# A change to a kernel

A Trainium2 kernel in raw Bass. Each change is traced through the code before it is run; then its result is given, and at the end why.

## The inputs

From the reference program:

~~~python
D_MODEL = 1024
BATCH = 1
SEQ = 512
DEPTH = 2
CHUNK = 64
CONV_W = 4
BR_W = 512
N_BRANCH = 3
DN_HEADS = 4
DN_DK = 128
DN_DV = 128
LRU_W = BR_W
LRU_BLOCKS = 8
LRU_BLK = LRU_W // LRU_BLOCKS
LRU_C = 8.0
LA_HEADS = 8
LA_HD = 64
LA_PAST = 8
LA_BAND = (LA_PAST + 1) * CHUNK
REL_CLIP = 128
MEM_LEN = 256
XA_HEADS = 4
XA_HD = D_MODEL // XA_HEADS
D_FF = 2816
ALPHA = (2 * DEPTH) ** 0.25
BETA = (8 * DEPTH) ** -0.25
LN_EPS = 1e-5
NORM_EPS = 1e-6
NEG_INF = -1e30
SPLITS = (DN_HEADS * DN_DK, DN_HEADS * DN_DK, DN_HEADS * DN_DV, DN_HEADS * DN_DV,
          DN_HEADS, DN_HEADS, LRU_W, LRU_W, LA_HEADS * LA_HD, LA_HEADS * LA_HD,
          LA_HEADS * LA_HD, N_BRANCH * D_MODEL)
N_IN = sum(SPLITS)
kernel_name = "hybrid_deltanet_rglru_chunkattn_deepnorm"
~~~

The reference program's inputs, by name, type and shape:

~~~text
x: float32 [1, 512, 1024]
mem: float32 [1, 256, 1024]
ln_g: float32 [2, 4, 1024]
ln_b: float32 [2, 4, 1024]
ffn_w12: float32 [2, 2, 1024, 5632]
ffn_w3: float32 [2, 2, 2816, 1024]
mix_w_in: float32 [2, 1024, 7688]
dn_conv_w: float32 [2, 4, 1536]
dn_a_log: float32 [2, 4]
dn_dt_bias: float32 [2, 4]
dn_norm_w: float32 [2, 128]
lru_conv_w: float32 [2, 4, 512]
lru_conv_b: float32 [2, 512]
lru_gate_w: float32 [2, 2, 8, 64, 64]
lru_gate_b: float32 [2, 2, 512]
lru_lambda: float32 [2, 512]
la_rel_bias: float32 [2, 8, 257]
w_branch: float32 [2, 3, 512, 1024]
mix_w_out: float32 [2, 1024, 1024]
xa_wq: float32 [2, 1024, 1024]
xa_wkv: float32 [2, 1024, 2048]
xa_wo: float32 [2, 1024, 1024]
~~~

## The kernel

This version passes the check below. Parts that the changes do not touch are left out, as marked.

~~~python
from contextlib import ExitStack, contextmanager
import numpy as np
import concourse.bass as bass
from concourse import mybir
F32 = mybir.dt.float32
F32R = mybir.dt.float32r
ALU = mybir.AluOpType
ACT = mybir.ActivationFunctionType
AX = mybir.AxisListType
P = 128
DEPTH = 2
SEQ = 512
DM = 1024
KD = DM // P
FF = 2816
KF = FF // P
BRW = 512
KB = BRW // P
NBR = 3
HA = 8
HDA = 64
# ... lines 22 to 26 left out
REL = 128
ALPHA = (2 * DEPTH) ** 0.25
LN_EPS = 1e-5
# ... lines 30 to 36 stand in the diff
PHASES = [("ffn_up0", 2 * KF, 2 * KF), ("ffn_down0", KD, 3 * KD), ("att_qk", 2 * KB, 2 * KB),
          ("att_v", CH, CH), ("lru_x", KB, KB), ("lru_g", KB, KB), ("mixer", 16 * HN, 13 * HN), ("mix_out", KD, KD), ("mem_k", KD, KD), ("mem_v", 4, KD),
          ("x_q", KD, KD), ("x_out", KD, KD), ("ffn_up1", 2 * KF, 2 * KF), ("ffn_down1", KD, 3 * KD)]
# ... lines 40 to 45 left out
def mixer_tiles():
    tiles, unit = [], 0
    def add(kind, a, b, at=0, ends=True):
# ... lines 49 to 61 left out
    for d in range(0, KD, 2):
        add("gate", 0, d)
        add("gate", 0, d + 1)
        add("up", 0, d, 0, ends=False)
        add("up", 0, d + 1, KB)
    return tiles
MIXER = mixer_tiles()
# ... lines 69 to 82 stand in the diff
FREE_D, FREE_A = {}, {}
_d = _a = 0
for _name, _tiles, _units in PHASES:
# ... lines 86 to 89 left out
P_LNG, P_LNB = 0, 4 * KD
# ... lines 91 to 99 left out
C_ID, C_CAUSAL, C_FLIP, C_LEVEL = 0, P, 2 * P, 3 * P
# ... lines 101 to 103 left out
        self.sem, self.per_layer, self.start = handle, per_layer, start
    def at(self, layer, n):
        return layer * self.per_layer + (self.start + n)
class StepSignal:
    def __init__(self, handle, steps, rounds):
        self.sem, self.steps, self.rounds, self.next = handle, steps, rounds, 0
    def after(self, layer, rnd, step):
        n = len(self.steps)
        return layer * (n * self.rounds) + rnd * n + (self.steps.index(step) + 1)
    def done(self, ins, step):
        assert self.steps[self.next % len(self.steps)] == step, (step, self.steps[self.next % len(self.steps)])
        self.next += 1
        return ins.then_inc(self.sem, 1)
class Chain:
    def __init__(self, eng, handle):
        self.eng, self.sem, self.base, self.n = eng, handle, 0, 0
    def link(self, ins):
        self.n += 1
        ins.then_inc(self.sem, 1)
        self.eng.wait_ge(self.sem, self.base + self.n)
    @contextmanager
    def loop(self, count, links):
        with self.eng.Fori(0, count) as i:
            base, n = self.base, self.n
            self.base = base + i * links
# ... lines 129 to 146 stand in the diff
           + [f"h{p}" for p in range(KB)] + [f"{x}{p}" for p in range(KB) for x in ("g_arg", "y", "y_lo")])
def trunk(nc, xT, memT, stream, par_d, ba_w_d, gate_w_d, table_d, const_d, ext_d, outT):
    with ExitStack() as ctx:
        def sem(name):
            return ctx.enter_context(nc.semaphore(name))
        def sb(name, shape, dt=F32, scope=ctx):
            return scope.enter_context(nc.sbuf_tensor(name, shape, dt))
# ... lines 154 to 157 left out
        wh = sb("wh", [P, SLOTS, UNIT], F32R)
        wl = sb("wl", [P, SLOTS, UNIT], F32R)
        const = sb("const", [P, CONST])
        par = sb("par", [P, PAR])
        tmp = [sb(f"tmp{n}", [P, SEQ]) for n in range(4)]
        y_sum = sb("y_sum", [P, SEQ])
# ... lines 164 to 170 stand in the diff
        warm = sb("warm", [P, 1])
        with ExitStack() as ffn:
            hh = sb("hh", [P, KF, SEQ], F32R, ffn)
            hl = sb("hl", [P, KF, SEQ], F32R, ffn)
        with ExitStack() as mix:
# ... lines 176 to 181 left out
            with ExitStack() as att:
# ... lines 183 to 185 left out
                bias = sb("bias", [P, HA, 2 * P], F32, att)
# ... lines 187 to 199 left out
            with ExitStack() as dn:
                yah = sb("yah", [P, KB, SEQ], F32R, dn)
                yal = sb("yal", [P, KB, SEQ], F32R, dn)
                with ExitStack() as heads:
                    dt_ = sb("decay", [P, CH, P], F32, heads)
                    mt = sb("mt", [P, CH, P], F32, heads)
                    qk = sb("qk", [P, CH, P], F32, heads)
                    kg = sb("kg", [P, CH, P], F32, heads)
                    kd = sb("kd", [P, CH, P], F32, heads)
                    vk = sb("vk", [P, CH, P], F32, heads)
                    dx = sb("dx", [P, 3, SEQ], F32, heads)
                    dz = sb("dz", [P, 2, SEQ], F32, heads)
                    dc = sb("dc", [P, 3, SEQ], F32, heads)
# ... lines 213 to 233 left out
        os_, tt = eg, dt_
        ident = const[:, C_ID:C_ID + P]
# ... lines 236 to 243 left out
        unit_loaded = [sem(f"unit_loaded{s}") for s in range(SLOTS)]
        hi_step, unit_split, unit_begun = sem("hi_step"), sem("unit_split"), sem("unit_begun")
        consts_set, waited_apart = sem("consts_set"), sem("waited_apart")
# ... lines 247 to 267 left out
        lru_act, lru_dve = StepSignal(sem("lru_act"), LRU_ACT, 1), StepSignal(sem("lru_dve"), LRU_DVE, 1)
# ... lines 269 to 273 left out
        dn_pe, dn_act, dn_dve = (StepSignal(sem(n), steps, HN) for n, steps in (("dn_pe", DN_PE), ("dn_act", DN_ACT), ("dn_dve", DN_DVE)))
# ... lines 275 to 281 left out
        dve_step, act_step = sem("dve_step"), sem("act_step")
        acc = ctx.enter_context(nc.psum_tensor("acc", [P, 4, SEQ], F32))
        aux = ctx.enter_context(nc.psum_tensor("aux", [P, 4, SEQ], F32))
        B4, B5, B6, B7 = (aux[:, n, :] for n in range(4))
        def x_sc(n):
            return tmp[(n % 4) // 2][:, (n % 2) * MEM:(n % 2 + 1) * MEM]
        def tiles(bank):
            bank = bank[:, :]
# ... lines 290 to 296 left out
        def _(sp):
# ... lines 298 to 300 left out
            with sp.Fori(1, ROUNDS) as i:
                for s in range(SLOTS):
                    sp.wait_ge(unit_split, i * SLOTS + (s - SLOTS + 1))
                    sp.dma_start(raw[:, s, :], stream[i * SLOTS + s]).then_inc(unit_loaded[s], 16)
# ... lines 305 to 307 left out
        @block.gpsimd
        def _(pool):
# ... lines 310 to 322 stand in the diff
                pool.tensor_tensor(wl[:, s, :], raw[:, s, :], wh[:, s, :].bitcast(F32), ALU.subtract).then_inc(unit_split, 1)
            for s in range(SLOTS):
                pool.wait_ge(unit_loaded[s], 16)
                split(0, s)
            with pool.Fori(1, ROUNDS) as i:
                for s in range(SLOTS):
                    pool.wait_ge(unit_loaded[s], i * 16 + 16)
                    wait_apart(pool, unit_begun, i * SLOTS + (s - SLOTS + 2))
                    split(i, s)
        @block.tensor
        def _(pe):
            def mm(out, w, x, start=True, stop=True):
                return pe.matmul(out, w, x, start=start, stop=stop, skip_group_check=True)
# ... lines 336 to 343 left out
            def unit(out, s, k_tiles, at, rhs, start, stop, ready=None, begins=True):
                for n, k in enumerate(k_tiles):
                    if ready is not None:
                        ready(k)
                    c = slice((at + n) * P, (at + n + 1) * P)
                    last = three(out, wh[:, s, c], wl[:, s, c], *rhs(k), start and n == 0,
                                 stop and n == len(k_tiles) - 1, begins=begins and n == 0)
                return last
            def of_x(k):
# ... lines 353 to 358 left out
            def simple_tile(l, name, n, ready=None, cols=slice(0, SEQ), rhs=of_x, i=0):
                free_bank(l, name, i * 4 + (n - 3))
                unit_here(l, i * 4 + (UNIT0[name] + n))
                unit(acc[:, n % 4, cols], n % SLOTS, range(KD), 0, rhs, True, True, ready).then_inc(acc_ready.sem, 1)
            def first_four(l, name, norm):
                free_bank(l, name, 0)
                ready = x_ready(l, norm)
                for k in range(KD):
                    ready(k)
                    for n in range(4):
# ... lines 369 to 371 left out
                        last = three(acc[:, n, :], wh[:, n, c], wl[:, n, c], *of_x(k), k == 0, k == KD - 1,
                                     begins=k == (KD - 1 if n else 0))
                        if k == KD - 1:
                            last.then_inc(acc_ready.sem, 1)
            def out_projection(l, name, norm, tile):
# ... lines 377 to 383 left out
                mm(B5, mean_w[:, :], sq_sum[:, :]).then_inc(sums_ready.sem, 1)
# ... lines 385 to 389 left out
            def ffn(l, which, norm):
                up, down = f"ffn_up{which}", f"ffn_down{which}"
# ... lines 392 to 397 left out
                def tile(i, n):
                    parts = [range(0, 8), range(8, 16), range(16, KF)]
# ... lines 400 to 405 left out
            def attention(l):
# ... lines 407 to 433 left out
                for m in range(4):
                    mm(aux[:, m, :], flip, bias[:, 2 * m:2 * m + 2, :]).then_inc(bias_flipped.sem, 1)
# ... lines 436 to 451 left out
                def values(h):
                    bank = acc[HDA * (h % 2):HDA * (h % 2) + HDA, (h // 2) % 2, :]
                    pe.wait_ge(turned_out.sem, turned_out.at(l, CH * (h + 1)))
                    if h % 2 == 0 and h >= 4:
                        pe.wait_ge(yc_lo.sem, yc_lo.at(l, h // 2 - 1))
                    for j in range(CH):
                        last = mm(bank[:, j * P:SEQ], av[:, j, h * HDA:(h + 1) * HDA], pt[:, j, j * P:SEQ],
                                  j == 0, j == CH - 1)
                    last.then_inc(att_out.sem, 1)
                score(0)
                score(1)
                for n in range(HA * CH):
# ... lines 464 to 466 left out
                    if n % CH == CH - 1:
                        values(n // CH)
                pe.wait_ge(yc_lo.sem, yc_lo.at(l, KB))
            def rg_lru(l):
                for n in range(KB):
                    simple_tile(l, "lru_x", n)
# ... lines 473 to 479 stand in the diff
                    if p >= 2:
                        pe.wait_ge(lru_act.sem, lru_act.after(l, 0, f"i{p - 2}"))
                    for g in range(2):
                        mm(aux[:, 2 * (p % 2) + g, :], gate_w[:, g, p, :], lc[:, p, :]).then_inc(lru_gates.sem, 1)
                fill(l, FILL_LRU)
                pe.wait_ge(lru_act.sem, lru_act.after(l, 0, "i3"))
            def ba_product(l):
                pe.wait_ge(mix_par_loaded[1], l * 16 + 16)
# ... lines 488 to 505 stand in the diff
                            pe.wait_ge(freed_d.sem, freed_d.at(l, FREE_D["mixer"] + MIXER_D[t - 4]))
                        else:
                            pe.wait_ge(freed_a.sem, freed_a.at(l, FREE_A["mixer"] + MIXER_A[t - 4]))
# ... lines 509 to 522 stand in the diff
                    def dve(step):
                        pe.wait_ge(dn_dve.sem, dn_dve.after(l, h, step))
# ... lines 525 to 549 stand in the diff
                            dve("decay_min")
                        for n in range(2):
                            c = 2 * m + n
                            tok = slice(c * P, (c + 1) * P)
                            for part in (1, 0):
# ... lines 555 to 557 left out
                    fill(l, FILL["inv0_turned"])
                    dve("t0")
                    act("kg")
                    dve("kd")
                    for c in range(CH):
# ... lines 563 to 568 stand in the diff
                            dve(f"n{s - 1}")
# ... lines 570 to 576 stand in the diff
                            dve("qk")
                        for c in range(CH):
                            last = mm(tiles(B6)[:, c, :], tiles(tmp[2])[:, c, :], tt[:, c, :])
                        done(last, f"qt{s}")
                        if s < LEVELS - 1:
# ... lines 582 to 587 stand in the diff
                    done(last, "w")
                    act("w")
                    dve("q_dec")
                    for c in range(CH):
                        fill(l, FILL.get(f"v{c}", 0))
# ... lines 593 to 601 left out
                        if c:
                            mm(o, state[:, :], dc[:, 0, c * P:(c + 1) * P], True, False)
                        done(mm(o, vn[:, :], qk[:, c, :], c == 0, True), f"o{c}")
                        if c < CH - 1:
# ... lines 606 to 617 stand in the diff
            def of_y(k):
                if k < KB:
                    return yah[:, k, :], yal[:, k, :]
# ... lines 621 to 641 left out
            def cross_attention(l):
# ... lines 643 to 660 left out
                def values(h):
                    pe.wait_ge(x_turned_out.sem, x_turned_out.at(l, CH * (h + 1)))
                    for m in range(2):
                        if h:
                            pe.wait_ge(xo_lo.sem, xo_lo.at(l, 2 * h + m - 1))
                        for j in range(KM):
                            f = slice((2 * h + m) * P, (2 * h + m + 1) * P)
                            last = mm(acc[:, 2 + m, :], xv[:, j, f], tmp[2 + j][:, :], j == 0, j == KM - 1)
                        last.then_inc(x_att_out.sem, 1)
                score(0)
                score(1)
                for n in range(HX * CH):
                    turn(n)
                    if n + 2 < HX * CH:
                        score(n + 2)
                    if n % CH == CH - 1:
# ... lines 677 to 683 stand in the diff
                attention(l)
                rg_lru(l)
                delta(l)
                merge(l)
                wait_apart(pe, freed_a.sem, freed_a.at(l, FREE_A["mixer"] + MIXER_A[-1]))
# ... lines 689 to 701 left out
        def _(act):
            chain = Chain(act, act_step)
            def fn(out, in_, func, **kw):
                return act.activation(out, in_, func, **kw)
            def tile_ready(l, name, n):
                act.wait_ge(acc_ready.sem, acc_ready.at(l, TILE0[name] + 1) + n)
            def ffn_inner(l, which):
                up = f"ffn_up{which}"
                with act.Fori(0, KF // 2) as i:
                    for m in range(2):
                        tile_ready(l, up, i * 4 + 2 * m)
                        act.wait_ge(freed_d.sem, freed_d.at(l, FREE_D[up] + 2 * m) + i * 4)
                        fn(tmp[0][:, :], acc[:, 2 * m, :], ACT.Tanh, scale=0.5).then_inc(silu_th.sem, 1)
                        act.wait_ge(freed_d.sem, freed_d.at(l, FREE_D[up] + 2 * m + 2) + i * 4)
# ... lines 716 to 723 left out
            def layer_norm(l, norm):
                act.wait_ge(variance.sem, variance.at(l, norm + 1))
                fn(tmp[0][:, :], tmp[3][:, :], ACT.Sqrt, bias=eps_0[:, :]).then_inc(deviation.sem, 1)
                act.wait_ge(par_loaded, l * 16 + 16)
                for d in range(KD):
                    act.wait_ge(centred.sem, centred.at(l, norm * KD + d + 1))
                    c = norm * KD + d
                    fn(xf[:, d, :], xf[:, d, :], ACT.Identity, scale=par[:, P_LNG + c:P_LNG + c + 1],
                       bias=par[:, P_LNB + c:P_LNB + c + 1]).then_inc(affine.sem, 1)
                    act.wait_ge(affine.sem, affine.at(l, norm * KD + d + 1))
                    fn(xh[:, d, :], xf[:, d, :], ACT.Copy).then_inc(x_hi.sem, 1)
            def attention(l):
                for n in range(2 * KB):
                    tile_ready(l, "att_qk", n)
                    dst, scale = (aq[:, n, :], HDA ** -0.5) if n < KB else (ak[:, n - KB, :], 1.0)
                    fn(dst, acc[:, n % 4, :], ACT.Copy, scale=scale).then_inc(freed_a.sem, 1)
# ... lines 740 to 755 left out
                for n in range(HA * CH):
# ... lines 757 to 759 left out
                    fn(s, s, ACT.Exp, bias=neg_max[:, n:n + 1], accum_out=row_sum[:, n:n + 1]).then_inc(exps.sem, 1)
# ... lines 761 to 766 left out
            def rg_lru(l):
                def dve(step):
                    act.wait_ge(lru_dve.sem, lru_dve.after(l, 0, step))
                def own(step):
                    act.wait_ge(lru_act.sem, lru_act.after(l, 0, step))
# ... lines 772 to 781 left out
                fn(lam[:, 2, :], lam[:, 1, :], ACT.Exp, scale=-1.0).then_inc(lam_exp.sem, 1)
                act.wait_ge(lam_ready.sem, lam_ready.at(l, 1))
                for p in range(KB):
                    mixer_tile(l, p)
                    for g, dst in enumerate((lr, li)):
                        act.wait_ge(lru_gates.sem, lru_gates.at(l, 2 * p + g + 1))
                        done(fn(dst[:, p, :], aux[:, 2 * (p % 2) + g, :], ACT.Tanh, scale=0.5,
                                bias=lam[:, 6 + g, p:p + 1]), f"{'ri'[g]}{p}")
                    own(f"r{p}")
                    done(fn(lx[:, p, :], lr[:, p, :], ACT.Exp, scale=lam[:, 4, p:p + 1], bias=lam[:, 4, p:p + 1]), f"a{p}")
                    done(fn(lr[:, p, :], lr[:, p, :], ACT.Tanh, scale=lam[:, 5, p:p + 1], bias=lam[:, 5, p:p + 1]), f"s{p}")
# ... lines 793 to 799 stand in the diff
                    done(fn(tmp[0][:, :], lg[:, p, :], ACT.Square), f"g_sq{p}")
                    dve(f"g_arg{p}")
                    done(fn(tmp[1][:, :], tmp[0][:, :], ACT.Tanh, scale=GELU_IN), f"g_th{p}")
                    dve(f"y{p}")
                    done(fn(ych[:, p, :], tmp[2][:, :], ACT.Copy), f"y_hi{p}")
            def delta_rows(l):
# ... lines 806 to 808 left out
                fn(rows[32:32 + HN, :], B7[32:32 + HN, :], ACT.Tanh, scale=0.5).then_inc(beta_th.sem, 1)
            def mixer_tile(l, t):
                kind, a, b = MIXER[t][:3]
                tile_ready(l, "mixer", t)
                if kind == "proj":
                    if a:
                        act.wait_ge(dn_dve.sem, dn_dve.after(l, a - 1, "conv2"))
# ... lines 816 to 823 left out
                elif a == 0 or b:
                    act.wait_ge(freed_d.sem, freed_d.at(l, FREE_D["mixer"] + MIXER_D[INDEX["up", 1, b - 1 if a else KD - 1]]))
# ... lines 826 to 832 stand in the diff
            def delta(l):
                act.wait_ge(cols_exp.sem, cols_exp.at(l, 1))
                for h in range(HN):
                    def dve(step):
                        act.wait_ge(dn_dve.sem, dn_dve.after(l, h, step))
                    def pe_(step):
# ... lines 839 to 856 stand in the diff
                    done(fn(hc[:, 1, :], hc[:, 1, :], ACT.Exp), "kd_exp")
                    done(fn(hc[:, 0, :], hc[:, 0, :], ACT.Exp), "last_exp")
                    pe_("k_turned")
                    for c in range(CH):
                        last = fn(kg[:, c, :], tiles(B4)[:, c, :], ACT.Identity, scale=cols[:, 2, c, h:h + 1],
                                  bias=eps_0[:, :])
                    done(last, "kg")
                    pe_("v_turned")
                    done(fn(vk[:, :, :], tiles(B6), ACT.Copy, scale=0.5), "vk")
                    pe_("inv0_turned")
                    done(fn(tmp[0][:, :], B4, ACT.Copy), "inv0")
                    for s in range(1, LEVELS):
                        pe_(f"p{s}")
                        done(fn(tmp[2][:, :], B4, ACT.Copy), f"p{s}")
                    pe_("w")
                    done(fn(tmp[2][:, :], B4, ACT.Copy, scale=-1.0), "w")
                    pe_(f"o{CH - 1}")
# ... lines 874 to 882 stand in the diff
                def split(d):
# ... lines 884 to 890 stand in the diff
                split(KD - 2)
                split(KD - 1)
# ... lines 893 to 902 left out
            def cross_attention(l):
                with act.Fori(0, 2) as i:
                    for n in range(4):
                        tile_ready(l, "x_q", i * 4 + n)
                        fn(xq[:, i * 4 + n, :], acc[:, n, :], ACT.Copy, scale=(DM // HX) ** -0.5).then_inc(freed_a.sem, 1)
# ... lines 908 to 965 left out
        def _(dve):
            chain = Chain(dve, dve_step)
            link = chain.link
            tt_, ts_, stt_ = dve.tensor_tensor, dve.tensor_scalar, dve.scalar_tensor_tensor
# ... lines 970 to 973 left out
            def ffn_inner(l, which):
                up = f"ffn_up{which}"
                with dve.Fori(0, KF // 2) as i:
                    for m in range(2):
                        j = i * 2 + m
                        dve.wait_ge(silu_th.sem, silu_th.at(l, which * KF + 1) + j)
                        stt_(tmp[1][:, :], tmp[0][:, :], 1.0, acc[:, 2 * m, :], ALU.add, ALU.mult).then_inc(freed_d.sem, 1)
                        dve.wait_ge(freed_d.sem, freed_d.at(l, FREE_D[up] + 2 * m + 1) + i * 4)
                        tile_ready(l, up, i * 4 + (2 * m + 1))
                        tt_(tmp[2][:, :], tmp[1][:, :], acc[:, 2 * m + 1, :], ALU.mult).then_inc(freed_d.sem, 1)
                        dve.wait_ge(inner_hi.sem, inner_hi.at(l, which * KF + 1) + j)
                        low(hl[:, j, :], tmp[2][:, :], hh[:, j, :]).then_inc(inner_lo.sem, 1)
            def out_projection(l, name, norm, factor, parts=False):
# ... lines 987 to 989 left out
                with dve.Fori(0, KD // 4) as i:
                    for n in range(4):
                        d = i * 4 + n
                        if parts:
                            tt_(xf[:, d, :], xh[:, d, :].bitcast(F32), xl[:, d, :].bitcast(F32), ALU.add).then_inc(x_whole.sem, 1)
                            dve.wait_ge(x_whole.sem, x_whole.at(l, 1) + d)
                        tile_ready(l, name, d)
                        stt_(xf[:, d, :], acc[:, n, :], factor, xf[:, d, :], ALU.mult, ALU.add).then_inc(freed_d.sem, 1)
                        dve.wait_ge(freed_d.sem, freed_d.at(l, FREE_D[name] + 1) + d)
                        wait_apart(dve, y_added.sem, y_added.at(l, norm * KD) + d)
                        tt_(y_sum[:, :], y_sum[:, :], xf[:, d, :], ALU.add).then_inc(y_added.sem, 1)
                        dve.wait_ge(y_sq.sem, y_sq.at(l, norm * KD + 1) + d)
                        wait_apart(dve, sq_added.sem, sq_added.at(l, norm * KD) + d)
                        tt_(sq_sum[:, :], sq_sum[:, :], tmp[3][:, :], ALU.add).then_inc(sq_added.sem, 1)
            def layer_norm(l, norm):
# ... lines 1005 to 1015 left out
                for d in range(KD):
                    link(tt_(xf[:, d, :], xf[:, d, :], tmp[0][:, :], ALU.mult))
                    tt_(xf[:, d, :], xf[:, d, :], tmp[1][:, :], ALU.subtract).then_inc(centred.sem, 1)
# ... lines 1019 to 1032 left out
            def attention(l):
                dve.wait_ge(mix_par_loaded[2], l * 16 + 16)
                dve.tensor_copy(ext[:, 0:P - 1], ext[:, P - 1:P].broadcast_to([HA, P - 1])).then_inc(ext_padded.sem, 1)
                delta_rows(l)
                for m in range(4):
                    dve.wait_ge(bias_flipped.sem, bias_flipped.at(l, 4))
                    dve.tensor_copy(bias[:, 2 * m:2 * m + 2, :], aux[:, m, :].rearrange("p (h k) -> p h k", h=2)).then_inc(bias_copied.sem, 1)
                dve.wait_ge(bias_copied.sem, bias_copied.at(l, 4))
                dve.memset(bias[0:P // 2, :, 3 * P // 2:2 * P], NEG).then_inc(bias_masked.sem, 1)
# ... lines 1042 to 1050 left out
                for n in range(HA * CH):
                    h, i = divmod(n, CH)
                    bank = aux[:, n % 2, :]
# ... lines 1054 to 1060 left out
                    tt_(sc[:, i, near], bank[:, near], bias[:, h, (0 if i else P):2 * P], ALU.add).then_inc(biased.sem, 1)
# ... lines 1062 to 1081 left out
            def rg_lru(l):
                def act_(step):
                    dve.wait_ge(lru_act.sem, lru_act.after(l, 0, step))
                done = lru_dve.done
                def own(step):
                    dve.wait_ge(lru_dve.sem, lru_dve.after(l, 0, step))
# ... lines 1088 to 1090 left out
                tt_(lam[:, 1, :], lam[:, 0, :], lam_p, ALU.max).then_inc(lam_arg.sem, 1)
# ... lines 1092 to 1121 left out
            def delta_rows(l):
# ... lines 1123 to 1127 left out
                tt_(tmp[0][r, :], tmp[0][r, :], row_f, ALU.max).then_inc(row_arg.sem, 1)
# ... lines 1129 to 1140 left out
                dve.tensor_copy(cols[:, 0, :, :], tiles(B6)[:, :, 0:HN]).then_inc(cols_ready.sem, 1)
            drained = [KB]
            def mixer_tile(l, t):
                r, d = MIXER[t][1:3]
                g = INDEX["gate", r, d]
                dve.wait_ge(freed_a.sem, freed_a.at(l, FREE_A["mixer"] + MIXER_A[g]))
                tile_ready(l, "mixer", t)
                gate = gt[:, r - 1 if r else d % 2, :]
                freed = freed_d.at(l, FREE_D["mixer"] + MIXER_D[t])
                if r == 1:
                    stt_(xf[:, d, :], gate, 1.0, acc[:, t % 4, :], ALU.add, ALU.mult).then_inc(freed_d.sem, 1)
                    return
                stt_(gate, gate, 1.0, acc[:, t % 4, :], ALU.add, ALU.mult).then_inc(freed_d.sem, 1)
                dve.wait_ge(freed_d.sem, freed)
                if r == 0:
# ... lines 1156 to 1162 stand in the diff
            def delta(l):
                for h in range(HN):
                    def act_(step):
                        dve.wait_ge(dn_act.sem, dn_act.after(l, h, step))
                    def pe_(step):
                        drain(l, filled_before(h, step))
                        dve.wait_ge(dn_pe.sem, dn_pe.after(l, h, step))
                    def own(step):
                        dve.wait_ge(dn_dve.sem, dn_dve.after(l, h, step))
# ... lines 1172 to 1191 stand in the diff
                        last = ts_(dt_[:, c, :], tiles(B5)[:, c, :], cols[:, 0, c, h:h + 1], 0.0, ALU.subtract, ALU.min)
                    done(last, "decay_min")
                    own("g_last")
                    done(tt_(hc[:, 1, :].rearrange("p (c a) -> p c a", a=1), hc[:, 0, :].rearrange("p (c a) -> p c a", a=1),
# ... lines 1196 to 1227 left out
                    for c in range(CH):
                        pe_(f"v{c}")
                        done(ts_(vn[:, :], B6[:, 0:P], cols[:, 1, c, h:h + 1], None, ALU.mult), f"v{c}")
                        if c < CH - 1:
                            pe_(f"s{c}")
                            if c == 0:
                                done(dve.tensor_copy(state[:, :], B7[:, 0:P]), "s0")
                            else:
                                act_("last_exp")
# ... lines 1237 to 1245 stand in the diff
                    done(stt_(tmp[2][:, :], tmp[2][:, :], par[:, P_NW:P_NW + 1], os_[:, :], ALU.mult, ALU.mult), "y")
                    act_("y_hi")
                    done(low(yal[:, h, :], tmp[2][:, :], yah[:, h, :]), "y_lo")
            def merge(l):
                def low_part(d):
# ... lines 1251 to 1257 stand in the diff
                low_part(KD - 2)
                low_part(KD - 1)
# ... lines 1260 to 1276 left out
                normalise(HX * CH - 1)
                out_low(HX - 1)
# ... lines 1279 to 1285 stand in the diff
                low(xl[:, k, :], xf[:, k, :], xh[:, k, :]).then_inc(x_lo.sem, 1)
            with chain.loop(DEPTH, LAYER_LINKS) as l:
# ... lines 1288 to 1305 left out
def pack(x, mem, ln_g, ln_b, ffn_w12, ffn_w3, mix_w_in, dn_conv_w, dn_a_log, dn_dt_bias, dn_norm_w, lru_conv_w,
         lru_conv_b, lru_gate_w, lru_gate_b, lru_lambda, la_rel_bias, w_branch, mix_w_out, xa_wq, xa_wkv, xa_wo):
    A = np.asarray
# ... lines 1309 to 1325 left out
    for l in range(DEPTH):
# ... lines 1327 to 1329 left out
        def ffn(n):
            up = stationary(A(ffn_w12[l, n]))
# ... lines 1332 to 1338 left out
        for kind, a, b, _, at in MIXER:
# ... lines 1340 to 1365 left out
        for n in range(2 * KB):
            half = slice(64 * (n % 2), 64 * (n % 2) + 64)
# ... lines 1368 to 1377 left out
def kernel(**inputs):
# ... lines 1379 to 1382 left out
    ins = {n: nc.dram_tensor(n, a.shape, mybir.dt.from_np(a.dtype), kind="ExternalInput").ap() for n, a in arrays.items()}
# ... lines 1384 to 1389 left out
~~~

## The check

Each version is built for the chip and then run in the instruction-level simulator with its race detector on. The run must end, and the outputs must be finite and agree with the reference within bounds. A version can fail by a data race, a semaphore race, a deadlock, NaN or inf, wrong values, a read of memory that it has not written, or a refusal by the build. The simulator fills memory that was never written with NaN and refuses most reads of bytes that still belong to an earlier tile.

## Change 1, to the kernel above

~~~diff
--- before.py
+++ after.py
@@ -30,7 +30,7 @@
 NORM_EPS = 1e-6
 NEG = -1e30
 LRU_C = 8.0
-LAYER_LINKS = 217
+LAYER_LINKS = 229
 UNIT = 1024
 SLOTS = 4
 LEVELS = 7
@@ -69,14 +69,17 @@
 MIXER_A = [sum(k[0] != "up" for k in MIXER[:t + 1]) for t in range(len(MIXER))]
 MIXER_D = [sum(k[0] == "up" for k in MIXER[:t + 1]) for t in range(len(MIXER))]
 INDEX = {k[:3]: t for t, k in enumerate(MIXER)}
-FILL_LRU = 4
-FILL = {"norm_sums": 5, "norm_q": 1, "inv0_turned": 3, "qt1": 1, "qt2": 1, "qt3": 1, "qt4": 1, "qt5": 1, "qt6": 1,
-        "v1": 1, "v2": 1, "rms_sums": 2, "rms_rows": 1}
-HALF_TILES = [sum(1 if k[0] == "up" else 2 for k in MIXER[:t + 1]) for t in range(len(MIXER))]
-FILL_END = HALF_TILES[INDEX["gate", 0, 1]]
+PART = 2
+FILL_LRU = 8
+FILL = {"sum_k": 9, "k_turned": 3, "inv0_turned": 6, "rms_sums": 2}
+FILL |= {f"p{s}": 2 for s in range(1, LEVELS)} | {f"qt{s}": 1 for s in range(1, LEVELS)}
+FILL |= {"w": 1, "v1": 1, "v2": 1, "v3": 1}
+PARTS = [(KB if k[0] == "up" else KD) // PART for k in MIXER]
+PARTS_TO = [sum(PARTS[:t + 1]) for t in range(len(MIXER))]
+FILL_END = PARTS_TO[INDEX["gate", 0, 1]]
 def filled_before(h, step):
     at = FILL_ORDER.index(step)
-    return min(FILL_END, 8 + FILL_LRU + h * sum(FILL.values()) + sum(FILL.get(s, 0) for s in FILL_ORDER[:at + 1]))
+    return min(FILL_END, 4 * PARTS[0] + FILL_LRU + h * sum(FILL.values()) + sum(FILL.get(s, 0) for s in FILL_ORDER[:at + 1]))
 OWNER = {"ffn_up0": "d", "ffn_down0": "d", "att_qk": "a", "att_v": "a", "lru_x": "a", "lru_g": "a", "mixer": "both",
          "mix_out": "d", "mem_k": "a", "mem_v": "a", "x_q": "a", "x_out": "d",
          "ffn_up1": "d", "ffn_down1": "d"}
@@ -129,18 +132,18 @@
             yield i
             assert self.n - n == links, f"{self.n - n} links in the loop's body, not {links}"
             self.base, self.n = base, n + count * links
-DN_PE = (["norm_sums", "decay_rows", "norm_q", "norm_k", "k_turned", "v_turned", "a01", "a23", "inv0_turned"]
+DN_PE = (["sum_k", "sum_q", "decay_rows", "k_turned", "v_turned", "a01", "a23", "inv0_turned"]
          + [f"{x}{s}" for s in range(1, LEVELS) for x in (("p", "qt", "q") if s < LEVELS - 1 else ("p", "qt"))]
          + ["w"] + [f"{x}{c}" for c in range(CH) for x in (("v", "o", "s") if c < CH - 1 else ("v", "o"))]
-         + ["rms_sums", "rms_rows"])
+         + ["rms_sums"])
 FILL_ORDER = DN_PE
-DN_ACT = (["th0", "th1", "th2", "sq_q", "sq_k", "norm_std", "exp_g", "decay_exp", "kd_exp", "last_exp", "kg", "vk",
+DN_ACT = (["th1", "th0", "th2", "sq_k", "sq_q", "std_k", "std_q", "exp_g", "decay_exp", "kd_exp", "last_exp", "kg", "vk",
            "inv0"] + [f"p{s}" for s in range(1, LEVELS)] + ["w", "o", "o_sq", "rms_std", "z_th", "y_hi"])
-DN_DVE = (["conv0", "conv1", "conv2", "silu0", "silu1", "silu2", "g_row", "norm_rec", "q_normed", "k_normed",
+DN_DVE = (["conv1", "conv0", "conv2", "silu1", "silu0", "silu2", "g_row", "k_normed", "q_normed",
            "g_last", "decay_min", "kd_arg", "decay", "kd", "m", "qk", "c0", "t0", "q_dec"]
           + [f"{x}{s}" for s in range(1, LEVELS) for x in (("c", "t", "n") if s < LEVELS - 1 else ("c", "t"))]
           + [f"{x}{c}" for c in range(CH) for x in (("v", "s") if c < CH - 1 else ("v",))]
-          + ["rms_rec", "o_normed", "z_gate", "y", "y_lo"])
+          + ["o_normed", "z_gate", "y", "y_lo"])
 LRU_ACT = ([f"{x}{p}" for p in range(KB) for x in ("r", "i", "a", "s")]
            + [f"q{p}" for p in range(KB)] + [f"{x}{p}" for p in range(KB) for x in ("g_sq", "g_th", "y_hi")])
 LRU_DVE = ([f"conv{p}" for p in range(KB)] + [f"{x}{p}" for p in range(KB) for x in ("q", "xi")]
@@ -164,7 +167,6 @@
         sq_sum = sb("sq_sum", [P, SEQ])
         ones = sb("ones", [P, P])
         mean_w = sb("mean_w", [P, P])
-        row_of = sb("row_of", [P, 2, 32])
         eps_rms = sb("eps_rms", [P, 1])
         eps_l2 = sb("eps_l2", [P, 1])
         eps_0 = sb("eps_0", [P, 1])
@@ -310,13 +312,9 @@
             pool.dma_start(const[:, :], const_d).then_inc(const_loaded, 16)
             pool.memset(ones[:, :], 1.0).then_inc(consts_set, 1)
             pool.memset(mean_w[:, :], 1.0 / DM).then_inc(consts_set, 1)
-            pool.memset(row_of[:, :, :], 0.0).then_inc(consts_set, 1)
             pool.memset(eps_rms[:, :], NORM_EPS).then_inc(consts_set, 1)
             pool.memset(eps_l2[:, :], 4 * NORM_EPS).then_inc(consts_set, 1)
             pool.memset(eps_0[:, :], 0.0).then_inc(consts_set, 1)
-            pool.wait_ge(consts_set, 6)
-            for r in range(2):
-                pool.memset(row_of[:, r, r:r + 1], 1.0).then_inc(consts_set, 1)
             def split(i, s):
                 pool.tensor_scalar(wh[:, s, :], raw[:, s, :], 1.0, 0.0, ALU.mult, ALU.add).then_inc(hi_step, 1)
                 pool.wait_ge(hi_step, i * SLOTS + (s + 1))
@@ -473,7 +471,7 @@
                 for n in range(KB):
                     simple_tile(l, "lru_g", n)
                 for p in range(KB):
-                    fill(l, 2)
+                    fill(l, PARTS[0])
                     pe.wait_ge(lru_dve.sem, lru_dve.after(l, 0, f"conv{p}"))
                     if p == 0:
                         pe.wait_ge(mix_par_loaded[0], l * 16 + 16)
@@ -488,18 +486,18 @@
                 for k in range(KD):
                     last = mm(B7[0:64, :], ba_w[:, k, :], xf[:, k, :], k == 0, k == KD - 1)
                 last.then_inc(ba_ready.sem, 1)
-            mixer = [(t, half) for t, k in enumerate(MIXER) for half in range(1 if k[0] == "up" else 2)]
+            mixer = [(t, part) for t in range(len(MIXER)) for part in range(PARTS[t])]
             mixer_at = [0]
-            def fill(l, pieces, branch_a=False):
-                for _ in range(pieces):
+            def fill(l, parts, branch_a=False):
+                for _ in range(parts):
                     if mixer_at[0] == len(mixer):
                         return
-                    t, half = mixer[mixer_at[0]]
+                    t, part = mixer[mixer_at[0]]
                     kind, a, b, u, at = MIXER[t]
                     if (kind, a) == ("up", 0) and not branch_a:
                         return
                     mixer_at[0] += 1
-                    if half == 0:
+                    if part == 0:
                         if t < 4:
                             free_bank(l, "mixer", t - 3)
                         elif MIXER[t - 4][0] == "up":
@@ -509,14 +507,13 @@
                         if at == 0:
                             unit_here(l, UNIT0["mixer"] + u)
                     o = acc[:, t % 4, :]
-                    if kind == "up":
-                        if (a, b) == (1, 0):
-                            pe.wait_ge(lru_dve.sem, lru_dve.after(l, 0, "y_lo3"))
-                        last = unit(o, u % SLOTS, range(KB * a, KB * a + KB), at, of_y, True, True, begins=at == 0)
-                    else:
-                        last = unit(o, u % SLOTS, range(KB * half, KB * half + KB), KB * half, of_x, half == 0,
-                                    half == 1, begins=half == 0)
-                    if kind == "up" or half == 1:
+                    if (kind, a, b, part) == ("up", 1, 0, 0):
+                        pe.wait_ge(lru_dve.sem, lru_dve.after(l, 0, "y_lo3"))
+                    at += part * PART
+                    k = (KB * a if kind == "up" else 0) + part * PART
+                    last = unit(o, u % SLOTS, range(k, k + PART), at, of_y if kind == "up" else of_x, part == 0,
+                                part == PARTS[t] - 1, begins=at == 0)
+                    if part == PARTS[t] - 1:
                         last.then_inc(acc_ready.sem, 1)
             def delta(l):
                 for h in range(HN):
@@ -525,25 +522,23 @@
                     def act(step):
                         pe.wait_ge(dn_act.sem, dn_act.after(l, h, step))
                     done = dn_pe.done
-                    fill(l, FILL["norm_sums"])
+                    fill(l, FILL["sum_k"])
+                    act("sq_k")
+                    done(mm(B7, ones[:, :], tmp[1][:, :]), "sum_k")
                     act("sq_q")
-                    mm(B4[0:32, :], row_of[:, 0, :], tmp[0][:, :], True, False)
-                    act("sq_k")
-                    done(mm(B4[0:32, :], row_of[:, 1, :], tmp[1][:, :], False, True), "norm_sums")
+                    done(mm(B6, ones[:, :], tmp[0][:, :]), "sum_q")
                     dve("g_row")
                     done(mm(B5, ones[0:HN, :], mt[0:HN, :, :]), "decay_rows")
-                    fill(l, FILL["norm_q"])
-                    dve("norm_rec")
-                    for r, bank in enumerate((B6, B7)):
-                        done(mm(bank, ident[0:2, r:r + 1].broadcast_to([2, P]), tmp[3][0:2, :]), ("norm_q", "norm_k")[r])
+                    fill(l, FILL["k_turned"])
                     dve("k_normed")
-                    act("norm_std")
                     for c in range(CH):
                         last = pe.transpose(tiles(B4)[:, c, :], dc[:, 1, c * P:(c + 1) * P], ident)
                     done(last, "k_turned")
+                    act("std_q")
                     for c in range(CH):
                         last = pe.transpose(tiles(B6)[:, c, :], dc[:, 2, c * P:(c + 1) * P], ident)
                     done(last, "v_turned")
+                    dve("q_normed")
                     for m, bank in enumerate((B7, B5)):
                         if m == 1:
                             act("exp_g")
@@ -563,6 +558,7 @@
                         last = pe.transpose(tiles(B4)[:, c, :], tt[:, c, :], ident)
                     done(last, "inv0_turned")
                     for s in range(1, LEVELS):
+                        fill(l, FILL[f"p{s}"])
                         dve(f"c{s}")
                         act("inv0" if s == 1 else f"p{s - 1}")
                         if s > 1:
@@ -570,7 +566,7 @@
                         for c in range(CH):
                             last = mm(tiles(B4)[:, c, :], tiles(tmp[1])[:, c, :], tiles(tmp[0])[:, c, :])
                         done(last, f"p{s}")
-                        fill(l, FILL.get(f"qt{s}", 0))
+                        fill(l, FILL[f"qt{s}"])
                         act(f"p{s}")
                         if s == 1:
                             act("vk")
@@ -582,6 +578,7 @@
                             for c in range(CH):
                                 last = mm(tiles(B7)[:, c, :], tt[:, c, :], tiles(tmp[2])[:, c, :])
                             done(last, f"q{s}")
+                    fill(l, FILL["w"])
                     dve(f"t{LEVELS - 1}")
                     for c in range(CH):
                         last = mm(tiles(B4)[:, c, :], kg[:, c, :], tt[:, c, :])
@@ -606,12 +603,9 @@
                             done(mm(B7[:, 0:P], kd[:, c, :], vn[:, :]), f"s{c}")
                     fill(l, FILL["rms_sums"])
                     act("o_sq")
-                    done(mm(B4[0:32, :], row_of[:, 0, :], tmp[3][:, :]), "rms_sums")
-                    fill(l, FILL["rms_rows"])
-                    dve("rms_rec")
-                    done(mm(B7, ident[0:2, 0:1].broadcast_to([2, P]), tmp[0][0:2, :]), "rms_rows")
+                    done(mm(B4, ones[:, :], tmp[3][:, :]), "rms_sums")
             def merge(l):
-                fill(l, 2 * 2, branch_a=False)
+                fill(l, 2 * PARTS[0])
                 wait_apart(pe, dn_dve.sem, dn_dve.after(l, HN - 1, "y_lo"))
                 fill(l, len(mixer), branch_a=True)
                 assert mixer_at[0] == len(mixer)
@@ -677,7 +671,7 @@
                         values(n // CH)
             pe.sem_inc(att_out.sem, 1)
             pe.sem_inc(x_att_out.sem, 1)
-            pe.wait_ge(consts_set, 8)
+            pe.wait_ge(consts_set, 5)
             pe.wait_ge(const_loaded, 16)
             with pe.Fori(0, DEPTH) as l:
                 ffn(l, 0, 0)
@@ -793,7 +787,7 @@
                 for p in range(KB):
                     dve(f"q{p}")
                     done(fn(lr[:, p, :], lr[:, p, :], ACT.Sqrt, scale=0.5, bias=eps_0[:, :]), f"q{p}")
-                drain(l, 8 + FILL_LRU)
+                drain(l, 4 * PARTS[0] + FILL_LRU)
                 for p in range(KB):
                     if p == 0:
                         dve("h3")
@@ -826,7 +820,7 @@
                 fn(gt[:, slot, :], acc[:, t % 4, :], ACT.Tanh, scale=0.5).then_inc(freed_a.sem, 1)
             drained = [KB]
             def drain(l, count):
-                while drained[0] < len(MIXER) and HALF_TILES[drained[0]] <= count:
+                while drained[0] < len(MIXER) and PARTS_TO[drained[0]] <= count:
                     if MIXER[drained[0]][0] != "up":
                         mixer_tile(l, drained[0])
                     drained[0] += 1
@@ -839,18 +833,19 @@
                         drain(l, filled_before(h, step))
                         act.wait_ge(dn_pe.sem, dn_pe.after(l, h, step))
                     done = dn_act.done
-                    for m in range(3):
+                    for m in (1, 0, 2):
                         dve(f"conv{m}")
                         done(fn(tmp[m][:, :], dc[:, m, :], ACT.Tanh, scale=0.5), f"th{m}")
-                    for m, name in enumerate("qk"):
+                    for m, name in ((1, "k"), (0, "q")):
                         dve(f"silu{m}")
                         done(fn(tmp[m][:, :], dc[:, m, :], ACT.Square), f"sq_{name}")
-                    pe_("norm_sums")
-                    dve("silu2")
-                    done(fn(tmp[2][0:32, :], B4[0:32, :], ACT.Sqrt, bias=eps_l2[0:32, :]), "norm_std")
+                    pe_("sum_k")
+                    done(fn(tmp[1][:, :], B7, ACT.Sqrt, bias=eps_l2[:, :]), "std_k")
+                    pe_("sum_q")
+                    done(fn(tmp[0][:, :], B6, ACT.Sqrt, bias=eps_l2[:, :]), "std_q")
                     pe_("decay_rows")
                     done(fn(eg[:, :], B5, ACT.Exp), "exp_g")
-                    drain(l, filled_before(h, "norm_q"))
+                    drain(l, filled_before(h, "k_turned"))
                     dve("decay_min")
                     done(fn(dt_[:, :, :], dt_[:, :, :], ACT.Exp), "decay_exp")
                     dve("kd_arg")
@@ -874,9 +869,8 @@
                     done(fn(os_[:, :], B5, ACT.Copy, scale=0.5), "o")
                     done(fn(tmp[3][:, :], B5, ACT.Square), "o_sq")
                     pe_("rms_sums")
-                    done(fn(tmp[1][0:32, :], B4[0:32, :], ACT.Sqrt, scale=1.0 / P, bias=eps_rms[0:32, :]), "rms_std")
+                    done(fn(tmp[1][:, :], B4, ACT.Sqrt, scale=1.0 / P, bias=eps_rms[:, :]), "rms_std")
                     done(fn(tmp[2][:, :], dz[:, h % 2, :], ACT.Tanh, scale=0.5), "z_th")
-                    drain(l, filled_before(h, "rms_rows"))
                     dve("y")
                     done(fn(yah[:, h, :], tmp[2][:, :], ACT.Copy), "y_hi")
             def merge(l):
@@ -884,7 +878,7 @@
                     act.wait_ge(merged.sem, merged.at(l, d + 1))
                     fn(mh[:, d, :], xf[:, d, :], ACT.Copy).then_inc(merged_hi.sem, 1)
                 for d in range(0, KD, 2):
-                    drain(l, HALF_TILES[INDEX["gate", 0, d + 1]])
+                    drain(l, PARTS_TO[INDEX["gate", 0, d + 1]])
                     if d:
                         split(d - 2)
                         split(d - 1)
@@ -1156,7 +1150,7 @@
                     dve.wait_ge(partial.sem, partial.at(l, d + 1))
                 tt_(xf[:, d, :], xf[:, d, :], gate, ALU.add).then_inc((partial if r else merged).sem, 1)
             def drain(l, count):
-                while drained[0] < len(MIXER) and HALF_TILES[drained[0]] <= count:
+                while drained[0] < len(MIXER) and PARTS_TO[drained[0]] <= count:
                     if MIXER[drained[0]][0] == "up":
                         mixer_tile(l, drained[0])
                     drained[0] += 1
@@ -1172,20 +1166,20 @@
                     done = dn_dve.done
                     def wide(x):
                         return x.rearrange("p (a b) -> p a b", a=1).broadcast_to([P, CH, P])
-                    for m in range(3):
+                    for m in (1, 0, 2):
                         dve.wait_ge(freed_a.sem, freed_a.at(l, FREE_A["mixer"] + MIXER_A[INDEX["proj", h, m]]))
                         done(conv(dc[:, m, :], dx[:, m, :], lambda tap: col(12 * h + P_CW + 4 * m + tap)), f"conv{m}")
-                    for m in range(3):
+                    for m in (1, 0, 2):
                         act_(f"th{m}")
                         done(stt_(dc[:, m, :], tmp[m][:, :], 1.0, dc[:, m, :], ALU.add, ALU.mult), f"silu{m}")
                     done(ts_(mt[0:HN, :, :].rearrange("p c m -> p (c m)"), rows[0:HN, :], const[0:HN, h:h + 1], None, ALU.mult), "g_row")
-                    drain(l, filled_before(h, "norm_sums"))
-                    act_("norm_std")
-                    done(dve.reciprocal(tmp[3][0:32, :], tmp[2][0:32, :]), "norm_rec")
-                    pe_("norm_q")
-                    done(stt_(dc[:, 0, :], dc[:, 0, :], float(P) ** -0.5, B6, ALU.mult, ALU.mult), "q_normed")
-                    pe_("norm_k")
-                    done(tt_(dc[:, 1, :], dc[:, 1, :], B7, ALU.mult), "k_normed")
+                    drain(l, filled_before(h, "sum_k"))
+                    act_("std_k")
+                    link(dve.reciprocal(tmp[1][:, :], tmp[1][:, :]))
+                    done(tt_(dc[:, 1, :], dc[:, 1, :], tmp[1][:, :], ALU.mult), "k_normed")
+                    act_("std_q")
+                    link(dve.reciprocal(tmp[0][:, :], tmp[0][:, :]))
+                    done(stt_(dc[:, 0, :], dc[:, 0, :], float(P) ** -0.5, tmp[0][:, :], ALU.mult, ALU.mult), "q_normed")
                     act_("exp_g")
                     done(dve.tensor_copy(hc[:, 0, :].rearrange("p (c a) -> p c a", a=1), tiles(B5)[:, :, P - 1:P]), "g_last")
                     for c in range(CH):
@@ -1237,9 +1231,8 @@
                                 done(stt_(state[:, :], state[:, :], hc[:, 0, c:c + 1], B7[:, 0:P], ALU.mult, ALU.add), f"s{c}")
                     drain(l, filled_before(h, "rms_sums"))
                     act_("rms_std")
-                    done(dve.reciprocal(tmp[0][0:32, :], tmp[1][0:32, :]), "rms_rec")
-                    pe_("rms_rows")
-                    done(tt_(os_[:, :], os_[:, :], B7, ALU.mult), "o_normed")
+                    link(dve.reciprocal(tmp[1][:, :], tmp[1][:, :]))
+                    done(tt_(os_[:, :], os_[:, :], tmp[1][:, :], ALU.mult), "o_normed")
                     act_("z_th")
                     done(stt_(tmp[2][:, :], tmp[2][:, :], 1.0, dz[:, h % 2, :], ALU.add, ALU.mult), "z_gate")
                     own("z_gate")
@@ -1251,7 +1244,7 @@
                     dve.wait_ge(merged_hi.sem, merged_hi.at(l, d + 1))
                     low(ml[:, d, :], xf[:, d, :], mh[:, d, :]).then_inc(merged_lo.sem, 1)
                 for d in range(0, KD, 2):
-                    drain(l, HALF_TILES[INDEX["up", 0, d + 1]])
+                    drain(l, PARTS_TO[INDEX["up", 0, d + 1]])
                     if d:
                         low_part(d - 2)
                         low_part(d - 1)
@@ -1279,7 +1272,7 @@
             dve.sem_inc(freed_d.sem, 4)
             dve.sem_inc(y_added.sem, 1)
             dve.sem_inc(sq_added.sem, 1)
-            dve.wait_ge(consts_set, 8)
+            dve.wait_ge(consts_set, 5)
             dve.wait_ge(const_loaded, 16)
             for k in range(KD):
                 dve.wait_ge(x_hi.sem, k + 1)
~~~

### Trace

1. The diff in order.
- `LAYER_LINKS` 217 → 229: chain base per layer.
- `PART`, `FILL_LRU`, `FILL`, `PARTS`, `PARTS_TO`, `FILL_END`, `filled_before`: mixer work counted in two-k-tile parts, banks `acc`.
- `DN_PE`, `DN_ACT`, `DN_DVE`: steps renamed and reordered on three semaphores.
- `row_of` and its memsets go; `consts_set` waits go 8 → 5.
- PE `rg_lru`, `fill`, `merge`: part-sized pieces.
- PE `delta`: `sum_k` in B7, `sum_q` in B6, `rms_sums` full height in B4, row broadcasts removed, new fill points.
- ACT: order 1, 0, 2; `std_k`, `std_q` and `rms_std` at 128 partitions in tmp[1], tmp[0], tmp[1]; one drain removed.
- DVE: same order; three reciprocals through `link`, products from tmp.
- `HALF_TILES` becomes `PARTS_TO` in the drains.

2. Constants. The memsets left are ones, mean_w, eps_rms, eps_l2, eps_0: five increments, matching both printed `wait_ge(consts_set, 5)`. ACT reads eps_0 first in `layer_norm`, after `variance` from DVE, which has waited for the five. The start of the ACT block is left out, so any wait of its own there is unseen.

3. Links. New links per head: k reciprocal, q reciprocal, rms reciprocal, 3. Four heads give 12, and 217 + 12 = 229. The removed `norm_rec` and `rms_rec` were `done`, not links, so nothing is subtracted. The loop assertion holds.

4. Step orders. PE issues sum_k, sum_q, decay_rows, k_turned, v_turned, a01, a23, as listed. ACT issues th1, th0, th2, sq_k, sq_q, std_k, std_q, exp_g, and ends o, o_sq, rms_std, z_th, y_hi. DVE issues conv1, conv0, conv2, silu1, silu0, silu2, g_row, k_normed, q_normed, g_last, and ends o_normed, z_gate, y, y_lo. All match. `conv2` is still the last conv, so `dn_dve.after(l, a - 1, "conv2")` still frees all of dx.

5. Does `sum_k` overwrite a B7 still being read? At h=0 the last readers are the LRU gates on ACT; PE has waited for `i3`. At h≥1 the last reader is DVE `s2` of the previous head. PE waits `sq_k`, which waited `silu1` of this head, whose count lies above all earlier DVE steps. B6: DVE `v3` precedes `silu0`, hence `sq_q`. Both close. The Trainium skill's PSUM page asks for ordering per bank × quadrant, and these waits give it.

6. Later use of those banks. `v_turned` rewrites B6 after `act("std_q")`. a01 rewrites B7 after `dve("q_normed")`, which follows `std_k` through `k_normed`. `k_turned` rewrites B4: its former reader, ACT `rms_std` of the previous head, precedes `std_k`, covered by `dve("k_normed")`. `decay_rows` rewrites B5; PE waited `o_sq` in the previous head. a23 keeps its `exp_g` and `decay_min` waits. `rms_sums` in B4 comes after `act("w")`, the last B4 reader.

7. tmp buffers. tmp[1]: th1 writes, silu1 reads, sq_k writes after `silu1`, PE reads, std_k overwrites after `pe_("sum_k")`, reciprocal after `act_("std_k")`, and `link` waits before `k_normed`. The VectorE page warns that same-engine read-after-write needs a semaphore; `link` supplies it. tmp[0] follows the same path through sum_q, and is next written by `inv0`, after inv0_turned, which follows q_normed. Removing ACT's `dve("silu2")` leaves tmp[2]: its next printed ACT write is `p1`, behind PE's `dve("c1")`, far above silu2. PE reads dc[:, 2] for v_turned after `k_normed`, which is above silu2. At the tail rms_std writes all of tmp[1]; its last PE reader, p6, precedes `rms_sums`. The next head's th1 waits conv1, above o_normed.

8. Values. A ones matrix [128,128] as stationary puts the column sum on every partition, so B7 and B6 hold what row plus broadcast gave before. eps_l2 and scale 1/P now cover 128 partitions, memset at full height. Each operand pair for DVE lies in SBUF from partition 0; ACT reads PSUM and writes SBUF. Legal and numerically equivalent. `mm(..., ones, tmp[1])` is F32 on both sides, 512 columns, one bank.

9. Fill arithmetic. proj and gate have 4 parts, up has 2. For gate: part 0 has k=0,1 at 0,1; part 1 k=2,3 at 2,3; part 3 k=6,7, stop and acc_ready. `begins=at == 0` is true only for part 0. An up tile with a=2, at=4 gives at 4 then 6, k 8..9 then 10..11, never `begins`; with at=0 it begins once, at part 0. `unit_here` tests `at == 0` before the addition. start and stop hit the first and last part. All agree with the old unit accounting.

10. Totals. Before delta: 16 + 8 = 24 parts, equal to the old 12 half tiles. Per head: 9+3+6+2 = 20, p 12, qt 6, w and v 4, total 42 (old 40). FILL_END: 16 proj, 16 gates and 16 ups before branch a, plus 2 gates, is 64+64+32+8 = 168. Head 3 starts at 150 and reaches 168 at inv0_turned; `fill` then returns at up 0, and `min(FILL_END, ...)` agrees. Merge's 8 parts add nothing, and its last fill finishes the list.

11. Does an added fill deadlock? Starting tile t needs t-4 released, and three intervening tiles hold at least 8 parts for pair patterns of gates and ups. At sum_k, ACT drains in `pe_("sum_k")` and DVE in its explicit drain, neither needing sum_k. At k_turned (3 parts), ACT drains before `decay_min`; DVE is drained only to sum_k. A gate ending in that window waits for an up ending at least 4 parts earlier, thus already drained by DVE. At inv0_turned, 6 parts remain under 8.

12. Middle trip, s=2. PE fills 2 before p2, with DVE drained to q1. ACT draining to p2 needs ups at most F(p2)−4, below F(q1). DVE at `pe_("q2")` drains ups whose gate ended at least 2 earlier, within F(p2), drained by ACT. No cycle. Last trips: w and v1..v3 add one each; for v3 ACT is already in the `pe_("o3")` drain, which handles the gate before blocking on o3. The removed rms_rows drain had no fill left behind it, as rms_sums covers the total.

13. Could a proj tile be drained one head too soon, since ends move from 64 to 66 and 104 to 108? Such a tile would wait on the next head's conv2 and block ACT. The lines placing proj tiles in `mixer_tiles` are left out, so this remains open; more work per head only helps proj tiles arrive in time for their own head. DVE's wait for proj m=1 first implies m=0 by the count, and conv2 waits for the highest.

14. Weighing. No printed line shows a fault. The riskiest new access is `sum_k` into B7 with full-height readers afterwards, closed by `act("sq_k")` before it and `dve("q_normed")` before a01. Residual risk lies in the unseen mixer order and the ACT prologue. The forecast is that the version passes.

Verdict before the run: it passes the check (chance of passing: 84 in 100).

### Result

The version passed the check.

## Why change 1 passed

A near version failed with a data race:

~~~text
RaceCondition: Single-core race (core 0)
WRITE(dc) without proper synchronization with prior op READ(dc) which is PE instruction #2463, but this WRITE is only synchronized with PE instructions through #2434.
Prior Instruction I-2165 :  PE Matmult out=[dt.float32@aux_set+1664:[[2048, 128], [1, 128]]] in=[dt.float32@dc_set:[[1536, 128], [1, 128]], dt.float32@dc_set+512:[[1536, 128], [1, 128]]] start_tensor_calc=True stop_tensor_calc=True tile_size=(128, 128) tile_position=(0, 0) 
[cut]
~~~

From that version to this one:

~~~diff
--- before.py
+++ after.py
@@ -539,4 +539,5 @@
                         last = pe.transpose(tiles(B6)[:, c, :], dc[:, 2, c * P:(c + 1) * P], ident)
                     done(last, "v_turned")
+                    dve("q_normed")
                     for m, bank in enumerate((B7, B5)):
                         if m == 1:
~~~

The riskiest place is the read of normalised q and k by the matmuls after `v_turned`. The old `DN_DVE` put `q_normed` before `k_normed`, so PE's `dve("k_normed")` also covered q. The change reverses them: DVE now writes `dc[:, 1, :]` first, then waits for `std_q` and rewrites `dc[:, 0, :]` in place. `dve("k_normed")` no longer covers `q_normed`, and `act("std_q")` only says that ACT's square root is done, not that DVE has scaled q. The new `dve("q_normed")` before the bank loop supplies the missing order.

The near version lacks only that line. Its message names a PE matmul that writes `aux_set+1664`, which is chunk 1 of B7 (1664 = 3 × 512 + 128), and reads `dc_set` and `dc_set+512`, the first chunks of `dc[:, 0, :]` and `dc[:, 1, :]`. The later write to dc, ordered with PE only through #2434 and not with #2463, is likely `q_normed`; the message does not name it. The rule comes from the message: a write by one engine must be synchronised with another engine's earlier read of the same bytes. Besides the race, PE could multiply unnormalised q; whether values differed was not run.

On a chip. No chip run of this version is shown, and a pass in the simulator leaves that open.

The trace in hindsight. The forecast was right, but the trace closed the decisive line for the wrong hazard. Steps 6 and 14 treat `dve("q_normed")` as guarding B7 before a01. B7's reader `std_k` was already covered by the earlier `dve("k_normed")`, which follows it. What the line alone protects is the read of `dc[:, 0, :]`, and no step followed that buffer across the swap of `q_normed` and `k_normed`; step 4 only matched the lists. Step 8 is false in one clause: B6 and B7 used to hold the broadcast reciprocals of the norms, and now hold the sums of squares, with the square root and reciprocal taken afterwards; its conclusion that the result is equivalent stands. The counts hold: 12 new links, 42 parts per head, 168 for `FILL_END`. The pass settles, for the simulator, the doubts that steps 2 and 13 left open on the ACT prologue and the proj order. Steps 10 to 13 partly rested on the left-out mixer order.

To carry over. When two steps on one semaphore swap places, list for each wait every earlier step it used to cover, and check that each buffer those steps write, such as q in `dc[:, 0, :]`, still has a wait before its next reader.
